# A change to a kernel

A Trainium2 kernel in raw Bass. Each change is traced through the code before it is run; then its result is given, and at the end why.

## The inputs

From the reference program:

~~~python
D_MODEL = 1024
BATCH = 1
SEQ = 2048
DEPTH = 1
DEC_BATCH = 8
DEC_SEQ = 4
PAST_LEN = 8192
PAGE_SIZE = 128
N_MIXERS = 4
D_BRANCH = D_MODEL // N_MIXERS
HEAD_DIM = 64
N_HEADS_A = D_BRANCH // HEAD_DIM
N_HEADS_B = D_BRANCH // HEAD_DIM
LORA_W = 64
LORA_A = 64
B_SHIFT_W = 3 * D_BRANCH + LORA_W + LORA_A
RWKV_SPLITS = (D_BRANCH, 2 * D_BRANCH, 3 * D_BRANCH, 3 * D_BRANCH + LORA_W)
POOL_WINDOWS = (2, 4, 8, 16)
N_POOL_GROUPS = len(POOL_WINDOWS)
POOL_GROUP_DIM = D_BRANCH // N_POOL_GROUPS
POOL_BUF = max(POOL_WINDOWS) - 1
CONV_WIDTH = 31
CONV_BUF = CONV_WIDTH - 1
Q_BLOCK = 128
IN_SIZES = (D_BRANCH, D_BRANCH, D_BRANCH, N_HEADS_A, D_BRANCH,
            B_SHIFT_W, D_BRANCH,
            D_BRANCH, D_BRANCH,
            2 * D_BRANCH, D_BRANCH)
D_IN = sum(IN_SIZES)
D_MIX = N_MIXERS * D_BRANCH
RMS_EPS = 1e-6
LN_EPS = 1e-5
GN_EPS = 64e-5
ATTN_SCALE = HEAD_DIM ** -0.5
kernel_name = 'hymba_fox_rwkv7_pool_conformer_step'
~~~

The reference program's inputs, by name, type and shape:

~~~text
x_prompt: float32 [1, 2048, 1024]
x_sample: float32 [8, 4, 1024]
cache_k: float32 [640, 1, 128, 4, 64]
cache_v: float32 [640, 1, 128, 4, 64]
cache_logf: float32 [640, 1, 128, 4]
state_wkv: float32 [8, 1, 4, 64, 64]
state_shift: float32 [8, 1, 896]
state_pool: float32 [8, 1, 15, 256]
state_conv: float32 [8, 1, 30, 256]
page_table: int32 [8, 64]
norm_g: float32 [1, 1024]
w_in: float32 [1, 1024, 3460]
fox_bf: float32 [1, 4]
rw_mu: float32 [1, 896]
rw_w0: float32 [1, 256]
rw_wup: float32 [1, 64, 256]
rw_a0: float32 [1, 256]
rw_aup: float32 [1, 64, 256]
rw_kk: float32 [1, 256]
rw_ka: float32 [1, 256]
rw_rk: float32 [1, 4, 64]
rw_gn_g: float32 [1, 256]
rw_gn_b: float32 [1, 256]
pool_w: float32 [1, 4, 64, 64]
pool_scale: float32 [1, 256]
conv_w: float32 [1, 31, 256]
conv_b: float32 [1, 256]
ln_g: float32 [1, 256]
ln_b: float32 [1, 256]
pw_out: float32 [1, 256, 256]
w_out: float32 [1, 1024, 1024]
final_norm_g: float32 [1024]
~~~

## The kernel

This version passes the check below. Parts that the changes do not touch are left out, as marked.

~~~python
import concourse.bass as bass
from concourse import mybir
from contextlib import ExitStack, contextmanager
F32 = mybir.dt.float32
BF16 = mybir.dt.bfloat16
I32 = mybir.dt.int32
ALU = mybir.AluOpType
ACT = mybir.ActivationFunctionType
AX = mybir.AxisListType
P = 128
D_MODEL, SEQ, DEC_BATCH, DEC_SEQ = 1024, 2048, 8, 4
SMP = DEC_BATCH * DEC_SEQ
T_ALL = SEQ + SMP
KT = D_MODEL // P
TT = SEQ // P
# ... lines 16 to 20 left out
UC0, U1D, U2D, GC0, R0, K0, V0, WA, GD0, KA, QA, GA, GB0 = 0, 2, 4, 6, 8, 10, 12, 14, 15, 17, 19, 21, 23
N_SLOTS = len(SLOT_COLS)
COL_VF, VF = 512, 260
X_SEEN = (32, 16, 16, 16, 32)
MIX_A, MIX_B, MIX_C, MIX_D = 0, 2, 4, 6
# ... lines 26 to 38 left out
PAGE, N_PAGES = 128, 64
# ... lines 40 to 44 left out
CH = 64
# ... lines 46 to 48 left out
PARS = 2 * NROW + 15 + 240 + 480 + 56
class Chain:
    def __init__(self, eng, sem):
        self.eng, self.sem, self.base, self.n = eng, sem, 0, 0
# ... lines 53 to 69 left out
def build(nc, I, O):
    ctx = ExitStack()
    with ctx:
# ... lines 73 to 75 left out
        def sem(name):
            return ctx.enter_context(nc.semaphore(name))
        zsD = nc.dram_tensor("zsD", [DEC_SEQ, 2, DEC_BATCH * P], F32, kind="Internal").ap()
        ncD = nc.dram_tensor("ncD", [4, SEQ], F32, kind="Internal").ap()
        zT = nc.dram_tensor("zT", [N_SLOTS, P, T_ALL], F32, kind="Internal").ap()
        psum = ctx.enter_context(nc.psum_tensor("psum", [P, 8, 512], F32))
        mixT = nc.dram_tensor("mixT", [8, P, T_ALL], F32, kind="Internal").ap()
# ... lines 83 to 89 left out
        pwo = sb("pwo", [P, 2, 256])
        lora = sb("lora", [P, 2, 256])
# ... lines 92 to 98 left out
        pars = sb("pars", [P, PARS])
# ... lines 100 to 104 left out
        HT = KT * T_ALL
        ARENA = 26200
        big = sb("big", [P, HT + ARENA])
        def area(off, *shape):
            n = 1
            for d in shape:
                n *= d
            a = big[:, off:off + n]
            assert off + n <= HT + ARENA
            if len(shape) == 2:
                a = a.rearrange("p (a b) -> p a b", a=shape[0])
            if len(shape) == 3:
                a = a.rearrange("p (a b c) -> p a b c", a=shape[0], b=shape[1])
            return a
# ... lines 119 to 156 left out
        x_in = [sem(f"x_in{c}") for c in range(CHUNKS)]
# ... lines 158 to 164 left out
        vf_evac = sem("vf_evac")
# ... lines 166 to 172 left out
        z_stored = [sem("z_stored0"), sem("z_stored1")]
        dve_chain = sem("dve_chain")
        consts_in = sem("consts_in")
        c_in = sem("c_in")
# ... lines 177 to 183 stand in the diff
        small_mm = sem("small_mm")
        small_read = sem("small_read")
# ... lines 186 to 207 left out
        st_stored = sem("st_stored")
# ... lines 209 to 212 left out
                return 10 + 2 * (g - 9)
            return 20 + g - 19
# ... lines 215 to 221 stand in the diff
        def blocks(j):
            return j // 8 + 1
        def width(j, c):
            return min(512, P * (j // 2 + 1) - 512 * c)
        first_block = [sum(blocks(x) for x in range(j)) for j in range(len(ITEMS) + 1)]
# ... lines 227 to 237 left out
        lo = area(HT + 25306, TT + 1, 4)
# ... lines 239 to 249 left out
        ck_in = [sem("ck_in0"), sem("ck_in1")]
# ... lines 251 to 253 left out
        nl_ready = sem("nl_ready")
# ... lines 255 to 260 left out
        ga_in = sem("ga_in")
        f_pad = sem("f_pad")
        s_mm = sem("s_mm")
        s_max = sem("s_max")
        p_ready = sem("p_ready")
        p_tr = sem("p_tr")
        pT_ready = sem("pT_ready")
        o_mm = sem("o_mm")
# ... lines 269 to 275 stand in the diff
        def part(base, off, *shape):
            n = 1
# ... lines 278 to 333 left out
        gn_sq_ready = sem("gn_sq_ready")
        gn_pre = sem("gn_pre")
# ... lines 336 to 346 stand in the diff
        sel4 = aux[0:4, 66:98]
        ones_a = area(HT + 25768, P)
        s_new = area(HT + 25896, SMP)
        m33 = area(HT + 25928, KSTEPS + 1)
# ... lines 351 to 365 left out
        gate_s = sb("gate_s", [P, 2, SMP])
        pidx = sb("pidx", [P, DEC_BATCH * DT], I32)
# ... lines 368 to 374 stand in the diff
        v_in = [sem(f"v_in{n}") for n in range(NSLOT)]
        sc_mm = sem("sc_mm")
        sc_read = sem("sc_read")
        qbd_ready = sem("qbd_ready")
        pids_in = sem("pids_in")
# ... lines 380 to 382 left out
        D0 = {n: per_pair[old] * NPAIR for n, old in again.items()}
# ... lines 384 to 398 left out
        def _(sp):
            def x_load(c):
                sp.dma_start(hT[:, :, c * CW:(c + 1) * CW], I['xT'][c]).then_inc(x_in[c], 16)
            def weights(n):
                if n >= 3:
                    sp.wait_ge(z_mm, max(10, 5 * (n - 1)))
                sp.dma_start(wbuf[:, n % 2], I['w_slots'][n]).then_inc(w_in[n % 2], 16)
            xp = I['x_prompt'][0]
            xs = I['x_sample'].rearrange("b t d -> (b t) d")
            sp.dma_start(hT[:, 0:4, 0:CW], I['xT'][0][:, 0:4, :]).then_inc(x_in[0], 16)
# ... lines 409 to 413 left out
            sp.dma_start(w_third, I['w_slots'][2]).then_inc(x_in[CHUNKS - 1], 16)
            for n in range(3, 7):
                weights(n)
            sp.dma_start(pidx[:, :], I['v_index']).then_inc(rows_in, 16)
            sp.dma_start(lidx[:, :], I['logf_index']).then_inc(rows_in, 16)
# ... lines 419 to 423 left out
            sp.dma_start(wvf, I['w_vf']).then_inc(pars_in, 16)
            sp.dma_start(dmask, I['diag_mask']).then_inc(rows_in, 16)
            sp.dma_start(rw_masks, I['rw_masks']).then_inc(rows_in, 16)
            sp.dma_start(bf_b, I['fox_bf'].to_broadcast([P, 4])).then_inc(rows_in, 16)
            sp.dma_start(aux[:, :], I['aux']).then_inc(rows_in, 16)
            sp.wait_ge(v_spread, 16 * DEC_SEQ)
            sp.dma_start(s_wkv[0], I['state_T']).then_inc(s_in, 16)
            for i in range(DEC_SEQ):
                sp.dma_start(v_row[i], zsD[i].unsqueeze(1).to_broadcast([2, 64, 1024])).then_inc(x_in[i], 16)
            for u in range(2):
                sp.wait_ge(z_stored[u], 16 * (11 - u))
            for t in range(2):
                sp.dma_start(qT_s[:, t, :], zT[QA + t][:, SEQ:T_ALL]).then_inc(a_in, 16)
                sp.dma_start(kT_s[:, t, :], zT[KA + t][:, SEQ:T_ALL]).then_inc(a_in, 16)
            sp.wait_ge(s_done, 1)
            sp.dma_start(O['wkvT_sample'], s_wkv[0]).then_inc(wkv_stored, 16)
            sp.wait_ge(wkv_stored, 16)
# ... lines 441 to 497 stand in the diff
            sp.wait_ge(sc_mm, KSTEPS)
            sp.wait_ge(wkv_copied, 1)
            sp.dma_start(O['wkv_prompt'][0, 0].rearrange("h v k -> v h k"), wkv_o[:, :].rearrange("p (h k) -> p h k", h=4)).then_inc(wkv_stored, 16)
            for t in range(2):
                sp.dma_start(g_rkk[:, t, :], rkk[t]).then_inc(gn_in, 16)
                sp.dma_start(g_v[:, t, :], rkv[4 + t]).then_inc(gn_in, 16)
                sp.wait_ge(z_stored[1 - t], 16 * (12 + t))
                sp.dma_start(gate_b[:, t, :], zT[GB0 + t]).then_inc(gn_in, 16)
            def out_weights(e):
                sp.dma_start(wo[e], I['w_out'][0, e * P:(e + 1) * P, :]).then_inc(wo_in, 16)
            for e in range(4):
                out_weights(e)
            def mix_load(T, n=P):
                u, c = T % 2, T * P
                if T < TT:
# ... lines 513 to 518 stand in the diff
                out_weights(e)
            sp.wait_ge(wkv_stored, 32)
# ... lines 521 to 525 left out
            sp.dma_start(gf[:, :], I['final_norm_g'].unsqueeze(0).to_broadcast([P, D_MODEL])).then_inc(pids_in, 16)
            def y_out(rows, u, n=P):
                sp.dma_start(rows, yb[0:n, u, :]).then_inc(kv_stored[u], 16)
            yp = O['y_prompt'][0]
# ... lines 530 to 551 left out
        def _(pool):
# ... lines 553 to 562 left out
            g.memset(lora[:], 0.0).then_inc(made, 1)
# ... lines 564 to 566 left out
            for q in range(4):
                t, h = q // 2, q % 2
                pool.dma_start(pw_diag[h * 64:h * 64 + 64, t, h * 64:h * 64 + 64], I['pool_w'][0, q]).then_inc(consts_in, 16)
            pool.dma_start(pwo[:, :, :], I['pw_out'][0].rearrange("(t p) o -> p t o", p=P)).then_inc(consts_in, 16)
            pool.dma_start(lora[0:64, 0, :], I['rw_wup'][0]).then_inc(consts_in, 16)
            pool.dma_start(lora[64:P, 1, :], I['rw_aup'][0]).then_inc(consts_in, 16)
# ... lines 573 to 579 left out
            def z_ready(slot):
                pool.wait_ge(z_stored[slot % 2], 16 * (slot // 2 + 1))
            def load_ext(dst, slot, buf, width, s):
                z_ready(slot)
                pool.dma_start(dst[:, buf:buf + SEQ], zT[slot][:, 0:SEQ]).then_inc(s, 16)
                pool.dma_start(history(dst, buf + SEQ, width)[:, :, buf:buf + DEC_SEQ], samples(zT[slot])).then_inc(s, 16)
# ... lines 586 to 589 left out
            for t in range(2):
                z_ready(U2D + t)
                pool.dma_start(u2d[:, t, :], zT[U2D + t]).then_inc(d_in, 16)
            pool.wait_ge(glu_ready, 6)
            for t in range(2):
                pool.dma_start(O['poolE'][t], ext_c[:, t, SEQ:POOL_EXT]).then_inc(out_stored, 16)
                pool.dma_start(O['convE'][t], ext_d[:, t, SEQ:CONV_EXT]).then_inc(out_stored, 16)
            pool.wait_ge(pooled_ready, 2)
            for t in range(2):
                z_ready(GC0 + t)
                pool.dma_start(gate_c[:, t, :], zT[GC0 + t]).then_inc(gc_in, 16)
            pool.wait_ge(small_read, reads_through(9))
            for t in range(2):
                pool.dma_start(mixT[MIX_C + t], pooled[:, t, :]).then_inc(mix_stored, 16)
# ... lines 604 to 614 left out
            for t in range(2):
                z_ready(GD0 + t)
                pool.dma_start(gate_d[:, t, :], zT[GD0 + t]).then_inc(gd_in, 16)
            pool.wait_ge(small_read, reads_through(29))
            for t in range(2):
                pool.dma_start(mixT[MIX_D + t], conv[:, t, :]).then_inc(mix_stored, 16)
# ... lines 621 to 651 left out
        def _(pe):
# ... lines 653 to 737 left out
            def value_rows(n):
# ... lines 739 to 743 left out
                else:
                    pe.wait_ge(vf_evac, n - CHUNKS + 1)
# ... lines 746 to 780 left out
            def turn_forget(first):
                if first:
                    pe.wait_ge(made, IDENT)
                    pe.wait_ge(vf_evac, TT + 1)
                    pe.wait_ge(nl_ready, 1)
# ... lines 786 to 826 left out
            def scores(j, c):
                i, pr = ITEMS[j]
# ... lines 829 to 848 left out
            def values(j, c):
                pr = ITEMS[j][1]
# ... lines 851 to 856 stand in the diff
                                                probsT[h][:, k * P:(k + 1) * P], start=(k == 0), stop=(k == j // 2),
# ... lines 858 to 863 stand in the diff
                for c in todo[0:2]:
                    scores(j + 1, c)
                if j > 0:
                    values(j - 1, blocks(j - 1) - 1)
                for c in range(blocks(j)):
                    turn(j, c)
                    if c == 0:
                        for x in todo[2:]:
# ... lines 872 to 877 stand in the diff
            G = ((0, 1), (2, 3))
            XB, SB_, OB = (4, 5), 6, 6
            def mm(out, l, r, start=True, stop=True):
                return nc.tensor.matmul(out, l, r, start=start, stop=stop, skip_group_check=True)
            def rwkv_pair(i, u, first):
# ... lines 883 to 979 left out
                def local(s):
                    at('tr', s + 1)
                    at('q', s + 1)
                    for t in range(2):
                        for n in range(2):
                            for hh in range(2):
                                for c in range(2):
                                    h = 2 * t + hh
                                    last = mm(psum[halves[hh], G[s][c], t * CH:(t + 1) * CH], tok[s][halves[c], 1, hc[h]] if n == 0 else sol[s][halves[c], h, CH:P],
# ... lines 989 to 995 stand in the diff
                tail(0)
                grams(1)
                tail(1)
                keys(0)
# ... lines 1000 to 1004 left out
                square(1, 0)
# ... lines 1006 to 1017 stand in the diff
                queries(1)
# ... lines 1019 to 1021 left out
            def carry(i, before, j):
# ... lines 1023 to 1026 left out
                if j < 4:
# ... lines 1028 to 1037 left out
                    for t in range(2):
                        for hh in range(2):
                            last = mm(psum[halves[hh], SB_, t * CH:(t + 1) * CH], trans[s][halves[hh], 2 * t + c, :], state[halves[hh], u * 4 + j, t * CH:(t + 1) * CH])
# ... lines 1041 to 1044 left out
                for s in range(2):
                    for t in range(2):
                        for c in range(2):
                            for hh in range(2):
# ... lines 1049 to 1068 stand in the diff
                rwkv_pair(i, 0, False)
                rwkv_pair(i, 1, False)
            for j in range(5):
                carry(NPAIR // 2, -1, j)
            pe.wait_ge(sc_read, KSTEPS)
            for ct in range(4):
                mm(psum[32 * ct:32 * ct + 32, 7, 0:SMP], sel4, nc_s[:, :], True, False)
            for n in range(4):
                e, pr = n // 2, n % 2
                for ct in range(4):
                    b = 2 * ct + e
                    last = mm(psum[32 * ct:32 * ct + 32, 7, 0:SMP], qbd[:, pr, b * 32:(b + 1) * 32], kT_s[:, pr, :], False, n == 3)
            last.then_inc(D['new_mm'], 1)
            pe.wait_ge(R['st'], 8 * NPAIR)
# ... lines 1083 to 1179 left out
        def _(act):
            act.dma_start(hT[:, 4:8, 0:CW], I['xT'][0][:, 4:8, :]).then_inc(x_in[0], 16)
# ... lines 1182 to 1215 left out
            def a_(out, in_, f, s, **kw):
                nc.scalar.activation(out, in_, f, **kw).then_inc(s, 1)
# ... lines 1218 to 1287 left out
            for n in range(19, 24):
                for c in range(CHUNKS):
# ... lines 1290 to 1294 left out
                    if n == 22 and c == 1:
# ... lines 1296 to 1299 left out
                        for i in range(DEC_SEQ):
                            act.dma_start(zsD[i].rearrange("h (b x) -> b h x", x=P), pars[i:SMP:DEC_SEQ, 339:595].rearrange("b (h x) -> b h x", h=2)).then_inc(v_spread, 16)
# ... lines 1302 to 1317 left out
            def soft(j, h):
                n = P * (j // 2 + 1)
                if h == 0:
                    act.wait_ge(s_max, j + 1)
                a_(rows_[j % 2][h][:, 0:n], rows_[j % 2][h][:, 0:n], ACT.Exp, p_ready, bias=nb[:, j % 2, h:h + 1], accum_out=lsum[:, j % 2, h:h + 1])
# ... lines 1323 to 1327 left out
                    act.wait_ge(p_tr, 2 * b + h + 1)
                    nc.scalar.copy(probsT[h][:, c * 512:c * 512 + width(j, c)], psum[:, 4 + h, 0:width(j, c)]).then_inc(pT_ready, 1)
# ... lines 1330 to 1338 stand in the diff
                    if more and c == min(1, blocks(j) - 1):
                        soft(j + 1, 0)
# ... lines 1341 to 1400 left out
            def probs_turned(blk):
                act.wait_ge(D['pT_tr'], D0['pT_tr'] + blk + 1)
                for hf in range(2):
                    x = blk * 1024 + hf * 512
                    nc.scalar.copy(scores_[:, x:x + 512], psum[:, 6 + hf, :]).then_inc(D['pT'], 1)
# ... lines 1406 to 1436 left out
        def _(dve):
            ch = Chain(dve, dve_chain)
            v = nc.vector
            dve.wait_ge(x_in[0], 32)
# ... lines 1441 to 1527 left out
            for n in range(7):
# ... lines 1529 to 1536 left out
                v.scalar_tensor_tensor(o[:, 0:SHIFT_EXT - 1], o[:, 0:SHIFT_EXT - 1], par7[:, 8 + n:9 + n],
                                       e[:, 1:SHIFT_EXT], ALU.mult, ALU.add).then_inc(sh_done, 1)
# ... lines 1539 to 1604 left out
            v.memset(vtok[:, TT, 256:VF], 0.0).then_inc(f_pad, 1)
# ... lines 1606 to 1609 left out
            for i in range(DEC_SEQ):
                dve.wait_ge(x_in[i], X_SEEN[i] + 16)
# ... lines 1612 to 1626 left out
            dve.wait_ge(vf_evac, TT + 1)
            v.tensor_tensor(lx, vtok[:, :, 256:VF], bf_b.unsqueeze(1).to_broadcast([P, TT + 1, 4]), ALU.add).then_inc(f_pre, 1)
# ... lines 1629 to 1631 left out
            v.tensor_tensor(lx, la, lx, ALU.subtract).then_inc(nl_ready, 1)
            dve.wait_ge(nl_ready, 1)
            v.tensor_scalar(lo, lx, -1.0, None, ALU.mult).then_inc(nl_ready, 1)
            dve.wait_ge(made, ONES_A)
            for n in range(4):
                if n in (0, 3):
                    dve.wait_ge(f_tr, n // 3 + 1)
                ch.link(v.tensor_tensor_scan(nc_[:, n * 512:(n + 1) * 512], ones_a[0:4, 0:1].to_broadcast([4, 512]), psum[0:4, 5 + n % 3, :],
                                             0.0 if n == 0 else nc_[:, n * 512 - 1:n * 512], ALU.mult, ALU.add))
# ... lines 1641 to 1644 left out
            for i in range(1, DEC_SEQ):
                ch.link(v.tensor_tensor(samples(nc_)[:, :, i], samples(nc_)[:, :, i - 1], fs[:, :, i], ALU.add))
            v.tensor_copy(nc_s[:, :], nc_[:, SEQ:T_ALL]).then_inc(f_copied, 1)
            dve.wait_ge(f_copied, 2)
            dve.sem_inc(nc_ready, 1)
            def diagonal(j):
# ... lines 1651 to 1657 stand in the diff
                b, w, last = first_block[j] + c, width(j, c), c == blocks(j) - 1
                if c == 0 and j == 1:
                    for u in range(2):
                        dve.wait_ge(z_stored[u], 16 * (13 - u))
# ... lines 1662 to 1664 left out
                for h in range(2):
                    row, bank = rows_[j % 2][h][:, c * 512:c * 512 + w], psum[:, 2 * (b % 2) + h, 0:w]
# ... lines 1667 to 1679 left out
            def negate(j):
# ... lines 1681 to 1687 left out
                v.tensor_scalar(nb[:, j % 2, :], mxd[:, j % 2, :], -1.0, None, ALU.mult).then_inc(s_max, 1)
            def scale_rows(j):
                dve.wait_ge(p_ready, 2 * j + 2)
                ch.link(v.reciprocal(linv[:, j % 2, :], lsum[:, j % 2, :]))
                for h in range(2):
# ... lines 1693 to 1703 stand in the diff
                    ch.link(v.memset(scores_[:, 0:1], 0.0))
                x = 1 + n * 1024
                ch.link(v.tensor_tensor_scan(scores_[:, x:x + 1024], ones_a[:, 0:1].to_broadcast([P, 1024]), scores_[:, x:x + 1024],
                                             0.0 if n == 0 else scores_[:, x - 1:x], ALU.mult, ALU.add))
            def decode_queries():
                ch.link(v.memset(qbd[:, :, :], 0.0))
                for h in range(4):
                    pr, hs = h // 2, slice((h % 2) * CH, (h % 2) * CH + CH)
                    to = qbd[hs, pr, :].rearrange("p (c e x) -> p c e x", c=4, e=2)
                    of = qT_s[hs, pr, :].rearrange("p (c e q) -> p c e q", c=4, e=2)
                    for e in range(2):
                        x = e * 16 + h * 4
                        ch.mark(v.tensor_copy(to[:, :, e, x:x + 4], of[:, :, e, :]))
                ch.join()
                dve.sem_inc(qbd_ready, 1)
            dve.wait_ge(ck_in[0], 16)
            for j in range(-1, len(ITEMS)):
                if j + 1 < len(ITEMS):
                    diagonal(j + 1)
                    for c in range(blocks(j + 1)):
# ... lines 1724 to 1742 stand in the diff
                def at(n, k, back=False):
                    if back and first:
# ... lines 1745 to 1747 left out
                def heads4(bank):
                    return psum[:, bank, 0:256].rearrange("p (h c) -> p h c", h=4)
                def masked_m():
                    at('gm_mm', 1)
                    at('sq_mm', 10, back=True)
                    for s in range(2):
                        v.tensor_tensor(mpow[s][:, 0].rearrange("p (t b) c -> p b t c", b=2), psum[:, XB[0]:XB[1] + 1, s * P:(s + 1) * P].rearrange("p b (t c) -> p b t c", t=2),
                                        mask_m[:, :].unsqueeze(1).unsqueeze(1).to_broadcast([P, 2, 2, CH]), ALU.mult).then_inc(R['gm'], 1)
                def masked(s):
                    at('gram', s + 1)
                    at('o1_mm', s + 1, back=True)
                    for b in range(2):
                        v.tensor_tensor(gmx[s][:, b::2, 0:4, :].rearrange("p t (n a) c -> p t n (a c)", n=2), psum[:, G[s][b], :].rearrange("p (t n c) -> p t n c", t=2, n=2),
                                        mask[:, :, :].rearrange("p a c -> p (a c)").unsqueeze(1).unsqueeze(1).to_broadcast([P, 2, 2, P]), ALU.mult).then_inc(R['gb'], 1)
                def first_inverse(s):
                    at('gb', 2 * s + 2)
                    at('x_mm', s + 1, back=True)
                    v.tensor_tensor(tinv[s][:, 0], gmx[s][:, :, 1, :], id64[:, :].unsqueeze(1).to_broadcast([P, 4, CH]), ALU.add).then_inc(R['tt0'], 1)
# ... lines 1766 to 1768 left out
                def inverse(s, l):
# ... lines 1770 to 1774 left out
                    v.tensor_tensor(tinv[s][:, l % 2], tinv[s][:, (l - 1) % 2], heads4(XB[s]), ALU.add).then_inc(R['tt'], 1)
# ... lines 1776 to 1784 left out
                def increments():
                    at('d_mm', 1)
                    at('pcur', 1)
                    v.tensor_tensor(d_st[:, :, :].rearrange("p c (n k) -> p c n k", n=4), psum[:, XB[0]:XB[1] + 1, 0:256].rearrange("p c (n k) -> p c n k", n=4),
                                    pcur[:, :, :].unsqueeze(3).to_broadcast([P, 2, 4, CH]), ALU.mult).then_inc(R['d'], 1)
                tail = (lambda j: None) if first else (lambda j: carry(i, u - 1, j))
                masked_m()
                tail(0)
                masked(0)
# ... lines 1794 to 1814 stand in the diff
                    queries(s)
                increments()
            def carry(i, before, j):
# ... lines 1818 to 1821 left out
                if j < 4:
# ... lines 1823 to 1825 left out
                    to = u * 4 + j + 1 if j < 3 else (1 - u) * 4
                    for t in range(2):
                        ts, c, n = slice(t * CH, (t + 1) * CH), j % 2, j // 2 * 2 + t
                        v.scalar_tensor_tensor(state[:, to, ts], psum[:, SB_, ts], pcur[:, c, n:n + 1], d_st[:, c, n * CH:(n + 1) * CH], ALU.mult, ALU.add).then_inc(R['st'], 1)
                    return
# ... lines 1831 to 1837 stand in the diff
                                    o_loc[s][:, :, :], ALU.add).then_inc(R['o'], 1)
            rwkv_pair(0, 0, True)
            rwkv_pair(0, 1, False)
            for i in range(1, NPAIR // 2):
                rwkv_pair(i, 0, False)
                rwkv_pair(i, 1, False)
            for j in range(5):
                carry(NPAIR // 2, -1, j)
# ... lines 1846 to 1850 left out
            dve.wait_ge(sc_read, KSTEPS)
# ... lines 1852 to 1854 left out
            for g, (t, cs) in enumerate(pieces):
                dve.wait_ge(gn_mm, g + 1)
                v.scalar_tensor_tensor(o_rw[:, t, cs], psum[:, g % 4, 0:CW], -1.0 / 64, o_rw[:, t, cs], ALU.mult, ALU.add).then_inc(gn_read, 1)
# ... lines 1858 to 1865 left out
            for c in range(CHUNKS):
# ... lines 1867 to 1874 left out
                for t in range(2):
                    v.scalar_tensor_tensor(o_rw[:, t, cs], o_rw[:, t, cs], par[:, t, PGB:PGB + 1], gate_b[:, t, cs], ALU.add, ALU.mult).then_inc(mixb_ready, 1)
# ... lines 1877 to 1892 left out
            dve.wait_ge(pids_in, 32)
            def residual(T, n=P):
# ... lines 1895 to 1898 left out
                v.tensor_tensor(row, row, psum[0:n, 2 * u:2 * u + 2, :].rearrange("p a b -> p (a b)"), ALU.add).then_inc(D['y_sum'], 1)
# ... lines 1900 to 1914 left out
            for T in range(TT):
                residual(T)
                if T == TT - 1:
                    final(T)
                    keep_values(DEC_BATCH - 1)
                    outputs_of(DEC_BATCH - 1)
                else:
# ... lines 1922 to 1928 stand in the diff
            final(TT, SMP)
OUTS = [('y_prompt', (1, 2048, 1024)), ('y_sample', (8, 4, 1024)),
        ('kT', (2, 128, 2080)), ('v_prompt', (1, 1, 2048, 4, 64)), ('logf_prompt', (1, 1, 2048, 4)),
        ('wkv_prompt', (1, 1, 4, 64, 64)), ('v_sample', (8, 1, 4, 4, 64)), ('logf_sample', (8, 1, 4, 4)),
        ('wkvT_sample', (128, 1024)), ('shiftE', (7, 128, 1 + SMP)), ('poolE', (2, 128, POOL_BUF + DEC_BATCH * POOL_S)),
        ('convE', (2, 128, CONV_BUF + DEC_BATCH * CONV_S))]
RESULTS = ('y_prompt', 'y_sample', 'k_prompt', 'v_prompt', 'logf_prompt', 'wkv_prompt', 'shift_prompt', 'pool_prompt', 'conv_prompt',
           'k_sample', 'v_sample', 'logf_sample', 'wkv_sample', 'shift_sample', 'pool_sample', 'conv_sample')
def kernel(**inputs):
# ... lines 1938 to 1941 left out
    arrays, I = {}, {}
    given = dict(inputs)
    keys = np.asarray(given.pop('cache_k'))[:, 0, ::-1].reshape(-1, PAGE, 2, 2, 64)
# ... lines 1945 to 1971 left out
    pages = np.asarray(given.pop('page_table')).astype(np.int32)
# ... lines 1973 to 1976 left out
    for name, a in given.items():
        a = np.ascontiguousarray(a)
        arrays["in_" + name] = a
        I[name] = nc.dram_tensor("in_" + name, a.shape, mybir.dt.from_np(a.dtype), kind="ExternalInput").ap()
    O = {n: nc.dram_tensor("out_" + n, s, F32, kind="ExternalOutput").ap() for n, s in OUTS}
# ... lines 1982 to 1986 left out
    keys = np.ascontiguousarray(out['kT'].reshape(256, T_ALL).T)
# ... lines 1988 to 1996 left out
~~~

## The check

Each version is built for the chip and then run in the instruction-level simulator with its race detector on. The run must end, and the outputs must be finite and agree with the reference within bounds. A version can fail by a data race, a semaphore race, a deadlock, NaN or inf, wrong values, a read of memory that it has not written, or a refusal by the build. The simulator fills memory that was never written with NaN and refuses most reads of bytes that still belong to an earlier tile.

## Change 1, to the kernel above

~~~diff
--- before.py
+++ after.py
@@ -177,7 +177,6 @@
         d_in = sem("d_in")
         pooled_ready = sem("pooled_ready")
         gc_in = sem("gc_in")
-        gates = sem("gates")
         glu_ready = sem("glu_ready")
         conv_done = sem("conv_done")
         gd_in = sem("gd_in")
@@ -215,7 +214,7 @@
         kq = area(HT + 13010, 2, 2, T_ALL)
         wvf = area(HT + 21330, KT, VF)
         vtok = area(HT + 8590, TT + 1, VF)
-        gate_a = area(12480, 2, T_ALL)
+        gate_a = [pars[:, 99 + n * P:99 + (n + 1) * P] for n in range(4)]
         rows_ = [[area(h * SEQ, SEQ) for h in range(2)], [zst[:, h, 0:SEQ] for h in range(2)]]
         probsT = (wbuf[:, :, :, :].rearrange("p a b c -> p (a b c)"), area(10240, SEQ))
         ITEMS = [(i, pr) for i in range(TT) for pr in range(2)]
@@ -269,7 +268,7 @@
         s_read = sem("s_read")
         scaled = sem("scaled")
         o_read = sem("o_read")
-        mixa_stored = sem("mixa_stored")
+        mixa_stored = [sem("mixa_stored0"), sem("mixa_stored1")]
         RHO, ALP, KTI, BTI, VAL = 0, 2, 4, 6, 8
         PW, NPAIR = 2 * P, TT // 2
         rin = area(0, 2, 10, PW)
@@ -336,11 +335,16 @@
         gn_root = sem("gn_root")
         mixb_ready = sem("mixb_ready")
         NSLOT, NRING, KSTEPS = 4, 3, 32
+        KEYS_AT = (6, 8, 10, 12, 14, 16, 18, 20, 22, 24, 25, 26, 27, 28, 29, 30)
+        SUMS_AT = (3, 11, 17, 19, 21, 23, 25, 27)
+        KEARLY = len(KEYS_AT)
+        KPAIR = (KSTEPS - KEARLY) // NPAIR
         scores_ = area(HT, 8193)
         k_ring = [x.rearrange("p (b i r c) -> p b i r c", b=DEC_BATCH, i=2, r=2)
                   for x in (area(HT + 17448, 4096), area(HT + 21544, 4096), zst[:, :, :].rearrange("p a b -> p (a b)")[:, 0:4096])]
         v_slot = area(HT + 17448, NSLOT, KV_ROW)
-        qbd = area(HT + 13010, 2, DEC_BATCH * 32)
+        qbd = lora
+        k_early = area(12480, 4096).rearrange("p (b i r c) -> p b i r c", b=DEC_BATCH, i=2, r=2)
         aux = area(HT + 25640, P)
         head_of, flip_of = aux[:, 0:1], aux[:, 1:2]
         nmask, sel = aux[:, 2:34], aux[:, 34:66].rearrange("p (e x) -> p e x", e=2)
@@ -368,7 +372,9 @@
         lidx = sb("lidx", [P, N_PAGES], I32)
         pidf = sb("pidf", [P, DEC_BATCH * DT])
         lidf = sb("lidf", [P, N_PAGES])
-        pids = area(HT + 14216, DEC_BATCH * N_PAGES)[0:1].bitcast(I32)
+        pids = pwo[0:1, :, :].rearrange("p t o -> p (t o)").bitcast(I32)
+        gate_in = [(x_in[n], X_SEEN[n] + 16) for n in range(4)]
+        k_early_in, K_EARLY0 = x_in[4], X_SEEN[4]
         idx_ready = sem("idx_ready")
         lf_in = sem("lf_in")
         k_in = [sem(f"k_in{n}") for n in range(NRING)]
@@ -441,57 +447,78 @@
             for t in range(2):
                 for m, first in ((0, KA), (1, QA)):
                     sp.dma_start(kq[:, m, t, :], zT[first + t]).then_inc(kq_in, 16)
+            sp.dma_start(pids[:, :], I['page_order'].rearrange("t b -> (t b)").unsqueeze(0)).then_inc(pids_in, 16)
+            def gate_load(j):
+                i, pr = ITEMS[j]
+                sp.dma_start(gate_a[j % 4], zT[GA + pr][:, i * P:(i + 1) * P]).then_inc(gate_in[j % 4][0], 16)
+            def gate_store(j):
+                i, pr = ITEMS[j]
+                sp.wait_ge(o_read, j + 1)
+                sp.dma_start(mixT[MIX_A + pr][:, i * P:(i + 1) * P], gate_a[j % 4]).then_inc(mixa_stored[j % 2], 16)
+                if j + 3 < len(ITEMS):
+                    if j > 0:
+                        sp.wait_ge(mixa_stored[1 - j % 2], 16 * ((j + 1) // 2))
+                    gate_load(j + 3)
+            for t in range(2):
+                sp.wait_ge(z_stored[1 - t], 16 * (11 + t))
+            for t in range(2):
+                sp.dma_start(gate_s[:, t, :], zT[GA + t][:, SEQ:T_ALL]).then_inc(ga_in, 16)
+            for j in range(3):
+                gate_load(j)
             sp.wait_ge(nc_ready, 1)
             sp.dma_start(ncD, nc_[:, 0:SEQ]).then_inc(nc_kept, 16)
             sp.wait_ge(nc_kept, 16)
             sp.dma_start(ck_first, ncD[:, 0:512].unsqueeze(0).to_broadcast([P, 4, 512])).then_inc(ck_in[0], 16)
             sp.wait_ge(z_mm, 5 * N_SLOTS)
-            for t in range(2):
-                sp.wait_ge(z_stored[1 - t], 16 * (11 + t))
-                sp.dma_start(gate_a[:, t, 0:512], zT[GA + t][:, 0:512]).then_inc(ga_in, 16)
             sp.dma_start(ck_rest, ncD[:, 512:SEQ].unsqueeze(0).to_broadcast([P, 4, SEQ - 512])).then_inc(ck_in[1], 16)
-            for t in range(2):
-                sp.dma_start(gate_a[:, t, 512:], zT[GA + t][:, 512:]).then_inc(ck_in[1], 16)
-            sp.wait_ge(o_read, 12)
-            for t in range(2):
-                sp.dma_start(O['kT'][t], zT[KA + t]).then_inc(st_stored, 16)
-            sp.wait_ge(vf_evac, TT + 1)
-            sp.dma_start(O['v_prompt'][0, 0].rearrange("(n p) h d -> p n (h d)", p=P), vtok[:, 0:TT, 0:256]).then_inc(st_stored, 16)
-            sp.dma_start(O['v_sample'].rearrange("b l t h d -> (b l t) (h d)"), vtok[0:SMP, TT, 0:256]).then_inc(st_stored, 16)
-            sp.wait_ge(nl_ready, 2)
-            sp.dma_start(O['logf_prompt'][0, 0].rearrange("(n p) h -> p n h", p=P), lo[:, 0:TT, :]).then_inc(st_stored, 16)
-            sp.dma_start(O['logf_sample'].rearrange("b l t h -> (b l t) h"), lo[0:SMP, TT, :]).then_inc(st_stored, 16)
-            sp.dma_start(O['shiftE'], zT[R0:R0 + 7, :, SEQ - 1:T_ALL]).then_inc(st_stored, 16)
-            sp.wait_ge(st_stored, 16 * 7)
-            sp.wait_ge(s_max, len(ITEMS))
-            sp.dma_start(pids[:, :], I['page_order'].rearrange("t b -> (t b)").unsqueeze(0)).then_inc(pids_in, 16)
             sp.wait_ge(pids_in, 16)
             def key_pages(k):
-                if k >= NRING:
+                if k < KEARLY:
+                    if k > 0:
+                        sp.wait_ge(sc_mm, k)
+                elif k - KEARLY >= NRING:
                     sp.wait_ge(sc_mm, k - NRING + 1)
                 _, pages = nc.values_load_multi_w_load_instructions(
                     pids[0:1, k * 16:(k + 1) * 16], engines=[mybir.EngineType.SP],
                     skip_runtime_bounds_check_because="page_table holds page numbers of the cache by its definition")
+                to, s = (k_early, k_early_in) if k < KEARLY else (k_ring[(k - KEARLY) % NRING], k_in[(k - KEARLY) % NRING])
                 for n, page in enumerate(pages):
-                    sp.dma_start(k_ring[k % NRING][:, n % DEC_BATCH, n // DEC_BATCH, :, :], I['k_pages'][bass.ds(page, 1)].rearrange("o p r c -> (o p) r c")).then_inc(k_in[k % NRING], 16)
+                    sp.dma_start(to[:, n % DEC_BATCH, n // DEC_BATCH, :, :], I['k_pages'][bass.ds(page, 1)].rearrange("o p r c -> (o p) r c")).then_inc(s, 16)
+            for j in range(len(ITEMS) - 2):
+                if j == 2:
+                    key_pages(0)
+                if j in KEYS_AT and KEYS_AT.index(j) + 1 < KEARLY:
+                    key_pages(KEYS_AT.index(j) + 1)
+                gate_store(j)
+                if j == 11:
+                    for t in range(2):
+                        sp.dma_start(O['kT'][t], zT[KA + t]).then_inc(st_stored, 16)
+                    sp.wait_ge(vf_evac, TT + 1)
+                    sp.dma_start(O['v_prompt'][0, 0].rearrange("(n p) h d -> p n (h d)", p=P), vtok[:, 0:TT, 0:256]).then_inc(st_stored, 16)
+                    sp.dma_start(O['v_sample'].rearrange("b l t h d -> (b l t) (h d)"), vtok[0:SMP, TT, 0:256]).then_inc(st_stored, 16)
+                    sp.wait_ge(nl_ready, 2)
+                    sp.dma_start(O['logf_prompt'][0, 0].rearrange("(n p) h -> p n h", p=P), lo[:, 0:TT, :]).then_inc(st_stored, 16)
+                    sp.dma_start(O['logf_sample'].rearrange("b l t h -> (b l t) h"), lo[0:SMP, TT, :]).then_inc(st_stored, 16)
+                    sp.dma_start(O['shiftE'], zT[R0:R0 + 7, :, SEQ - 1:T_ALL]).then_inc(st_stored, 16)
+            sp.wait_ge(st_stored, 16 * 7)
+            sp.wait_ge(s_max, len(ITEMS))
             def pair_load(n):
                 u = n % 2
                 sp.dma_start(rin[:, u, 0:8, :], rwS.rearrange("m t p c -> p (m t) c")[:, :, n * PW:(n + 1) * PW]).then_inc(r_in[u], 16)
                 sp.dma_start(rin[:, u, 8:10, :], rkv[4:6].rearrange("t p c -> p t c")[:, :, n * PW:(n + 1) * PW]).then_inc(r_in[u], 16)
-            key_pages(0)
+            key_pages(KEARLY)
             sp.wait_ge(p_tr, 2 * first_block[len(ITEMS) - 1])
             pair_load(0)
             sp.wait_ge(p_tr, 2 * first_block[len(ITEMS)])
-            key_pages(1)
-            sp.wait_ge(o_read, len(ITEMS))
+            key_pages(KEARLY + 1)
+            gate_store(len(ITEMS) - 2)
+            gate_store(len(ITEMS) - 1)
             pair_load(1)
-            for t in range(2):
-                sp.dma_start(mixT[MIX_A + t][:, 0:SEQ], gate_a[:, t, 0:SEQ]).then_inc(mixa_stored, 16)
-            key_pages(2)
+            key_pages(KEARLY + 2)
             for n in range(NPAIR):
-                for j in range(4):
-                    if n * 4 + j + NRING < KSTEPS:
-                        key_pages(n * 4 + j + NRING)
+                for j in range(KPAIR):
+                    if KEARLY + n * KPAIR + j + NRING < KSTEPS:
+                        key_pages(KEARLY + n * KPAIR + j + NRING)
                 if n + 2 < NPAIR:
                     sp.wait_ge(R['q'], 2 * n + 2)
                     pair_load(n + 2)
@@ -513,6 +540,8 @@
                     sp.dma_start(mt[u][:, 0:2, 0:n], mixT[MIX_A:MIX_A + 2].rearrange("e p t -> p e t")[:, :, c:c + n]).then_inc(q_in[u], 16)
                 sp.dma_start(mt[u][:, 2:6, 0:n], mixT[MIX_C:MIX_D + 2].rearrange("e p t -> p e t")[:, :, c:c + n]).then_inc(q_in[u], 16)
             sp.wait_ge(D['new_mm'], D0['new_mm'] + 1)
+            for u in range(2):
+                sp.wait_ge(mixa_stored[u], 8 * len(ITEMS))
             mix_load(0)
             sp.wait_ge(gn_mm, 4 * CHUNKS)
             for e in range(4, 8):
@@ -851,6 +880,8 @@
                 pe.wait_ge(pT_ready, 2 * (first_block[j] + c) + 2)
                 if c == 0 and j >= 2:
                     pe.wait_ge(o_read, j - 1)
+                if c == 0 and j - 1 in KEYS_AT:
+                    pe.wait_ge(sc_read, KEYS_AT.index(j - 1) + 1)
                 for k in range(4 * c, 4 * c + width(j, c) // P):
                     for h in range(2):
                         last = nc.tensor.matmul(psum[h * 64:h * 64 + 64, 6 + j % 2, 0:P], vtok[:, k, (2 * pr + h) * 64:(2 * pr + h + 1) * 64],
@@ -858,6 +889,23 @@
                                                 tile_position=(0, h * 64), skip_group_check=True)
                 if c == blocks(j) - 1:
                     last.then_inc(o_mm, 1)
+            def key_step(k, bank, pages):
+                if k > 0:
+                    pe.wait_ge(sc_read, k)
+                for n in range(4):
+                    e, pr = n // 2, n % 2
+                    for ct in range(4):
+                        b = 2 * ct + e
+                        last = nc.tensor.matmul(psum[32 * ct:32 * ct + 32, bank, 0:256].rearrange("p (i c) -> p i c", i=2), qbd[:, pr, b * 32:(b + 1) * 32],
+                                                pages[:, b, :, pr, :], start=(n == 0), stop=(n == 3), skip_group_check=True)
+                last.then_inc(sc_mm, 1)
+            def early_keys(j):
+                k = KEYS_AT.index(j)
+                if k == 0:
+                    pe.wait_ge(qbd_ready, 1)
+                pe.wait_ge(k_early_in, K_EARLY0 + 256 * (k + 1))
+                pe.wait_ge(o_read, j)
+                key_step(k, 6 + (j + 1) % 2, k_early)
             scores(0, 0)
             for j in range(len(ITEMS)):
                 todo = list(range(blocks(j + 1))) if j + 1 < len(ITEMS) else []
@@ -872,6 +920,8 @@
                             scores(j + 1, x)
                     else:
                         values(j, c - 1)
+                if j in KEYS_AT:
+                    early_keys(j)
             values(len(ITEMS) - 1, blocks(len(ITEMS) - 1) - 1)
             halves = [slice(0, CH), slice(CH, P)]
             hc = [slice(h * CH, (h + 1) * CH) for h in range(4)]
@@ -989,7 +1039,11 @@
                                               gmx[s][halves[c], h, 2 if n == 0 else 0, :], n == 0, n == 1)
                     last.then_inc(R['o1_mm'], 1)
                 def keys(j):
-                    key_step((2 * i + u) * 4 + j)
+                    n = (2 * i + u) * KPAIR + j
+                    if n == 0:
+                        pe.wait_ge(o_read, len(ITEMS))
+                    pe.wait_ge(k_in[n % NRING], 256 * (n // NRING + 1))
+                    key_step(KEARLY + n, 7, k_ring[n % NRING])
                 tail = (lambda j: None) if first else (lambda j: carry(i, u - 1, j))
                 grams_m()
                 grams(0)
@@ -1006,12 +1060,11 @@
                 tail(4)
                 keys_values(0)
                 keys_values(1)
-                keys(1)
                 for l in range(1, 6):
                     square(0, l)
                     square(1, l)
-                    if l in (2, 4):
-                        keys(1 + l // 2)
+                    if l == 2:
+                        keys(1)
                 solve(0)
                 solve(1)
                 queries(0)
@@ -1049,20 +1102,6 @@
                                 x = s * 256 + t * P + c * CH
                                 last = mm(psum[halves[hh], OB, x:x + CH], state[halves[hh], u * 4 + 2 * s + c, t * CH:(t + 1) * CH], qT_r[s][halves[hh], t, c * CH:(c + 1) * CH])
                 last.then_inc(R['o2_mm'], 1)
-            def key_step(k):
-                if k == 0:
-                    pe.wait_ge(qbd_ready, 1)
-                    pe.wait_ge(o_read, len(ITEMS))
-                pe.wait_ge(k_in[k % NRING], 256 * (k // NRING + 1))
-                if k > 0:
-                    pe.wait_ge(sc_read, k)
-                for n in range(4):
-                    e, pr = n // 2, n % 2
-                    for ct in range(4):
-                        b = 2 * ct + e
-                        last = mm(psum[32 * ct:32 * ct + 32, 7, 0:256].rearrange("p (i c) -> p i c", i=2), qbd[:, pr, b * 32:(b + 1) * 32],
-                                  k_ring[k % NRING][:, b, :, pr, :], n == 0, n == 3)
-                last.then_inc(sc_mm, 1)
             rwkv_pair(0, 0, True)
             rwkv_pair(0, 1, False)
             for i in range(1, NPAIR // 2):
@@ -1330,9 +1369,6 @@
             for h in range(2):
                 soft(0, h)
             for j in range(len(ITEMS)):
-                if j == 8:
-                    act.wait_ge(ck_in[1], 48)
-                    a_(gate_s[:, :, :], gate_a[:, :, SEQ:T_ALL], ACT.Copy, gates)
                 more = j + 1 < len(ITEMS)
                 for c in range(blocks(j)):
                     turned(j, c)
@@ -1651,7 +1687,7 @@
                 i, pr = ITEMS[j]
                 c, x = i // 4, i % 4 * P
                 if j == 8:
-                    dve.wait_ge(ck_in[1], 48)
+                    dve.wait_ge(ck_in[1], 16)
                 ch.link(v.tensor_tensor(ck_diag[:, j % 2], decays(c)[:, 2 * pr:2 * pr + 2, x:x + P], dmask.unsqueeze(1).to_broadcast([P, 2, P]), ALU.add))
             def row_max(j, c):
                 i, pr = ITEMS[j]
@@ -1693,11 +1729,16 @@
                     v.tensor_scalar(diag[:, j % 2, h, :], ident[:, :], linv[:, j % 2, h:h + 1], None, ALU.mult).then_inc(scaled, 1)
             def finish(j):
                 i, pr = ITEMS[j]
-                gate = gate_a[:, pr, i * P:(i + 1) * P]
                 dve.wait_ge(o_mm, j + 1)
-                if j == 0:
-                    dve.wait_ge(ga_in, 32)
-                v.tensor_tensor(gate, psum[:, 6 + j % 2, 0:P], gate, ALU.mult).then_inc(o_read, 1)
+                dve.wait_ge(gate_in[j % 4][0], gate_in[j % 4][1] + 16 * (j // 4 + 1))
+                v.tensor_tensor(gate_a[j % 4], psum[:, 6 + j % 2, 0:P], gate_a[j % 4], ALU.mult).then_inc(o_read, 1)
+            def key_scores(k, bank):
+                dve.wait_ge(sc_mm, k + 1)
+                x = scores_[:, k * 256:(k + 1) * 256]
+                v.tensor_tensor_reduce(x, psum[:, bank, 0:256], x, 1.0, 0.0, ALU.add, ALU.max, m33[:, k:k + 1]).then_inc(sc_read, 1)
+            def early_scores(j):
+                if j in KEYS_AT:
+                    key_scores(KEYS_AT.index(j), 6 + (j + 1) % 2)
             def forget_sums(n):
                 if n == 0:
                     dve.wait_ge(lf_in, 16 * N_PAGES)
@@ -1724,19 +1765,18 @@
                         row_max(j + 1, c)
                         if j >= 1 and c == min(1, blocks(j + 1) - 1):
                             finish(j - 1)
+                            early_scores(j - 1)
                     negate(j + 1)
                     scale_rows(j + 1)
-                    if 20 <= j < 28:
-                        forget_sums(j - 20)
+                    if j == 1:
+                        decode_queries()
+                    if j in SUMS_AT:
+                        forget_sums(SUMS_AT.index(j))
                 else:
                     v.memset(state[:, 0, :], 0.0).then_inc(state_zero, 1)
-                    decode_queries()
                     finish(j - 1)
+                    early_scores(j - 1)
             finish(len(ITEMS) - 1)
-            def key_scores(k):
-                dve.wait_ge(sc_mm, k + 1)
-                x = scores_[:, k * 256:(k + 1) * 256]
-                v.tensor_tensor_reduce(x, psum[:, 7, 0:256], x, 1.0, 0.0, ALU.add, ALU.max, m33[:, k:k + 1]).then_inc(sc_read, 1)
             XB, SB_, OB = (4, 5), 6, 6
             G = ((0, 1), (2, 3))
             def rwkv_pair(i, u, first):
@@ -1794,21 +1834,20 @@
                 tail(1)
                 masked(1)
                 first_inverse(0)
-                key_scores((2 * i + u) * 4)
+                key_scores(KEARLY + (2 * i + u) * KPAIR, 7)
                 tail(2)
                 power(0, 0)
                 first_inverse(1)
                 tail(3)
                 power(1, 0)
                 tail(4)
-                key_scores((2 * i + u) * 4 + 1)
                 for l in range(1, 6):
                     for s in range(2):
                         if l < 5:
                             power(s, l)
                         inverse(s, l)
-                    if l in (2, 4):
-                        key_scores((2 * i + u) * 4 + 1 + l // 2)
+                    if l == 2:
+                        key_scores(KEARLY + (2 * i + u) * KPAIR + 1, 7)
                 at('st', 8, back=True)
                 v.tensor_copy(pcur[:, :, :].rearrange("p c (s t) -> p c s t", s=2), pend[:, :, bass.ds(i * 8 + 4 * u, 4)].rearrange("p t (s c) -> p c s t", s=2)).then_inc(R['pcur'], 1)
                 for s in range(2):
@@ -1831,7 +1870,6 @@
                 at('o2_mm', 1)
                 at('o1', 2)
                 if isinstance(i, int) and i == 0 and before == 0:
-                    dve.wait_ge(mixa_stored, 32)
                     ch.mark(v.tensor_copy(o_rw[:, :, SEQ:T_ALL], o_smp[:, :, :]))
                 for s in range(2):
                     v.tensor_tensor(o_rw[:, :, bass.ds(i * (4 * P) + (2 * before + s) * P, P)], psum[:, OB, s * 256:(s + 1) * 256].rearrange("p (t c) -> p t c", t=2),
@@ -1922,7 +1960,7 @@
                     final(T)
                     finished(T)
             dve.wait_ge(D['o'], D0['o'] + 4 * DEC_BATCH)
-            dve.wait_ge(gates, 1)
+            dve.wait_ge(ga_in, 32)
             dve.wait_ge(D['y_mm'], D0['y_mm'] + TT - 1)
             v.tensor_tensor(mt[0][:, 0:2, 0:SMP], o_s[:, :, :], gate_s[:, :, :], ALU.mult).then_inc(mixas_ready, 1)
             residual(TT, SMP)
~~~

### Trace

1. Hunks in order, without judgement.
- `gates` is dropped. `gate_a` becomes four 128-column slots in `pars[:, 99:611]`. `mixa_stored` becomes two semaphores.
- `KEYS_AT` (16 entries), `SUMS_AT` (8), `KEARLY`=16 and `KPAIR`=2 are new. `qbd` moves to `lora`, `k_early` takes `area(12480, 4096)`, and `pids` moves to `pwo` row 0.
- `gate_in` reuses `x_in[0..3]`; `k_early_in` reuses `x_in[4]`.
- SP: per-item gate loads and stores, `gate_s` by DMA on `ga_in`, early `key_pages`, output stores at j=11, and new `mixa_stored` waits before `mix_load(0)`.
- PE: `key_step` takes a bank; `early_keys(j)` uses bank `6 + (j + 1) % 2`; `values` gains a `sc_read` wait; RWKV keeps two steps per pair.
- ACT: the `gate_s` copy goes. DVE: `ck_in[1]` 48 becomes 16; `finish`, `early_scores`, `decode_queries` at j=1, and earlier `forget_sums`; the `mixa_stored` wait goes; `gates` becomes `ga_in` 32.

2. Sizes. `qbd` needs 2 × 8 × 32 = 2 × 256, exactly `lora`. `pids` needs 8 × 64 = 512 words, exactly one row of `pwo`. `k_early` is 8·2·2·128 = 4096 and ends at 16576, below HT = 8 × 2080 = 16640. `gate_a[3]` ends at column 611.

3. Do the gate slots hit live `pars` data? PARS is `2*NROW + 15 + 240 + 480 + 56`. The ACT staging at column 339 fits 99 + 240, so 99 is the end of parameters and 15 columns, with 240 + 480 matching pool and conv histories (8·15·2, 8·30·2). The zsD DMAs read 339:595, and SP has passed `sp.wait_ge(v_spread, 16 * DEC_SEQ)`. The copies out of the histories are in omitted lines. SP also passed `s_done` and late `z_stored` counts, so no printed reader remains.

4. Can the reused `x_in` counts meet an old wait? `v_row[i]` brings `x_in[i]` to X_SEEN+16, which DVE waits for before the decode ends in `s_done`. SP waits `s_done` before any gate load. `finish(0)` waits 32+16+16 = 64, the first gate load exactly. `x_in[4]` starts at 32, and sixteen page DMAs add 256; `early_keys` waits 32+256(k+1). The next batch needs `sc_mm >= k`, issued after PE consumed the former one, so two batches never share the count.

5. Gate ring by hand. Loads 0, 1, 2 come first. Store 0 waits `o_read` 1 and then loads 3 in a fresh slot. Store 1 waits `mixa_stored[0] >= 16` and loads 4 in slot 0, whose store was number 0. At j=11 the wait is `mixa_stored[0] >= 96`: six even stores 0..10, after which 14 goes to slot 2, last stored by item 10. At j=28 the load is 31; the last three stores load nothing. Each semaphore ends at 16·16 = 256 = 8·32, the value awaited before `mix_load(0)`.

6. Are GA slots stored before they are read? Slot 21 is the eleventh odd slot and slot 22 the twelfth even one; the loop waits `z_stored[1]` 176 and `z_stored[0]` 192. Both precede the `gate_s` and slot loads. DVE reads `gate_s` after `ga_in` 32, which has just two increments.

7. Banks. `early_keys(6)` writes bank 7, last used by `values(5)`; `pe.wait_ge(o_read, j)` with 6 means `finish(5)` has read it. `values(7, 0)` writes bank 7 next and waits `sc_read >= 1`. `values(6)` accumulates in bank 6, which is another bank, so a start flag cannot clear its bits. At j=24, 25 the steps k=9, 10 use banks 7 and 6 with waits on `sc_read` 9 and 10. At j=30 bank 7 is used, and `values(31, 0)` waits 16. RWKV's first step waits `o_read` 32 before bank 7. The Trainium skill's PSUM page makes bank sharing by two engines an error, and these waits keep them apart.

8. Does the loop lock? DVE iteration 7 runs `row_max(8, 0)` and `(8, 1)`, `finish(6)`, then `early_scores(6)`. PE ran `early_keys(6)` at the end of iteration 6, needing only `finish(5)` from DVE iteration 6. PE iteration 7 issues scores(8, 0..1) and the last values(6) before anything that needs `sc_read` 1. At j=31 DVE's else branch runs `finish(30)`, then `early_scores(30)`, without needing values(31). No cycle.

9. SP against this. `key_pages(0)` comes at j=2, with pages for k=0 needed at PE j=6. At j=6 SP waits `sc_mm` 1 for `key_pages(1)`; gates 7 and 8 are already loaded, so PE and DVE reach that step without SP. At j=24, 25 batch 10 is fetched after sc_mm 10 and used one item later. `key_pages(15)` comes at j=29; gates 30 and 31 were loaded at stores 27 and 28, so waiting `s_max` 32 next blocks nobody.

10. `k_early` space: SP has waited `z_mm` 125 and `o_read` 2 before writing, later than the old gate load there. The removed DVE `mixa_stored` wait guarded this area for `o_rw`. Does another reader remain? DVE passed `sc_mm` 16 in `early_scores(30)`, after the last PE read. It closes.

11. Forget sums before scores. Sum m covers indexes through 1024(m+1); step k needs through 256k+255, so sum k//4. Steps 0, 4, 8, 12 run in iterations 7, 15, 23, 28; sums 0..3 in 3, 11, 17, 19; sums 4..7 by 27, before RWKV. Sum m+1 starts from `scores_[1024(m+1)]`, altered only by step 4(m+1), which is later. Between a scan and its reader stand further `ch.link` operations; `Chain`'s body is omitted. The pool gather feeding `lf_in` is also omitted, so its ability to finish by j=3 is not visible.

12. RWKV ring. Steps 16, 17, 18 load rings 0, 1, 2. Step 19 waits `sc_mm` 17, the end of step 16; n=15 is the last, waiting 256·6 on ring 0, which received n=0, 3, ..., 15, six batches. Pair 0 uses 16 and 17, both already issued, before SP needs its `sc_mm` 18. DVE's two `key_scores` match PE's two `keys`.

13. `decode_queries` at j=1 reads `qT_s` with no `a_in` wait inside. No DVE wait on `a_in` is printed; the old placement also relied on an order made outside the function. `lora`'s PE reads precede attention matmuls whose completion DVE has already seen, and matmuls complete in order. `m33` at HT+25928 is written from iteration 7 instead of after attention; what else lies there is not printed.

14. Other removed waits: `ck_in[1]` now gets one DMA, and 16 is awaited. The moved output stores still total seven, and 112 is awaited before the rings overwrite `kq`, `lo` and later areas. `pwo` loses its PE readers before slot 20 as far as the order shows.

15. Every printed count, bank and ring closes. The riskiest new access is the key result in the idle output bank, closed by `pe.wait_ge(o_read, j)` and the `sc_read` wait in `values`. The remaining risk is hidden: `a_in`, `lf_in`, `m33`, and aliases of `lora`, `pwo` and `pars`. The forecast is a pass.

Verdict before the run: it passes the check (chance of passing: 75 in 100).

### Result

The version passed the check.

## Why change 1 passed

A near version failed with a semaphore race:

~~~text
SemaphoreRace: SP (I-152) waits for semaphore $191 mixa_stored >= 16, which can be met by SP (I-147) (incremented it to 16) and also by SP (I-150) (incremented it to 32): on hardware the wait may pass after either.
~~~

From that version to this one:

~~~diff
--- before.py
+++ after.py
@@ -178,5 +178,4 @@
         pooled_ready = sem("pooled_ready")
         gc_in = sem("gc_in")
-        gates = sem("gates")
         glu_ready = sem("glu_ready")
         conv_done = sem("conv_done")
@@ -270,5 +269,5 @@
         scaled = sem("scaled")
         o_read = sem("o_read")
-        mixa_stored = sem("mixa_stored")
+        mixa_stored = [sem("mixa_stored0"), sem("mixa_stored1")]
         RHO, ALP, KTI, BTI, VAL = 0, 2, 4, 6, 8
         PW, NPAIR = 2 * P, TT // 2
@@ -456,8 +455,8 @@
                 i, pr = ITEMS[j]
                 sp.wait_ge(o_read, j + 1)
-                sp.dma_start(mixT[MIX_A + pr][:, i * P:(i + 1) * P], gate_a[j % 4]).then_inc(mixa_stored, 16)
+                sp.dma_start(mixT[MIX_A + pr][:, i * P:(i + 1) * P], gate_a[j % 4]).then_inc(mixa_stored[j % 2], 16)
                 if j + 3 < len(ITEMS):
                     if j > 0:
-                        sp.wait_ge(mixa_stored, 16 * j)
+                        sp.wait_ge(mixa_stored[1 - j % 2], 16 * ((j + 1) // 2))
                     gate_load(j + 3)
             for t in range(2):
@@ -542,5 +541,6 @@
                 sp.dma_start(mt[u][:, 2:6, 0:n], mixT[MIX_C:MIX_D + 2].rearrange("e p t -> p e t")[:, :, c:c + n]).then_inc(q_in[u], 16)
             sp.wait_ge(D['new_mm'], D0['new_mm'] + 1)
-            sp.wait_ge(mixa_stored, 16 * len(ITEMS))
+            for u in range(2):
+                sp.wait_ge(mixa_stored[u], 8 * len(ITEMS))
             mix_load(0)
             sp.wait_ge(gn_mm, 4 * CHUNKS)
~~~

The easiest place to break was the slot-reuse wait in `gate_store`. Store j is already queued when SP waits for store j-1 before `gate_load(j + 3)`.

The near version counted both on one semaphore. At j=1 it waited `mixa_stored >= 16`. The message names two increments that can meet it: I-147 (to 16) and I-150 (to 32). These are stores 0 and 1, since only `gate_store` raises that semaphore and they are its first two increments. The chip rule agrees: with two DMAs in flight on one semaphore, the later one's engine completions can fill the earlier one's count. Slot 0 could then be reloaded while its store still reads it, wherever the packets of the two do not share a ring.

Here the store counts on `mixa_stored[j % 2]` and the wait is `sp.wait_ge(mixa_stored[1 - j % 2], 16 * ((j + 1) // 2))`. At j=1 that is 16 on semaphore 0, which only store 0 has incremented. At j=28 it is 224 on semaphore 1, from odd stores 1 to 27. The value always equals every increment issued on that semaphore so far, so none can substitute for another.

Stores 29 and 31 can overlap on semaphore 1, but the only later wait on each semaphore is 256, the full total. The rule comes from the message and from the Trainium skill's DMA page ("One semaphore per in-flight slot, not one per stream").

The trace in hindsight. Step 5 decided it: 16 at j=1, 96 at j=11 and 256 at the end all recount correctly. It treated the wait as slot reuse, however, and never asked whether store j's own increment could meet it, which is exactly what failed in the near version. Step 3 (pool and conv histories in `pars`), step 10 (where `o_rw` lies) and step 14 (readers of `pwo`) rest on left-out lines or inference. Steps 11 and 13 left `lf_in`, `a_in`, the `ch.link` body and `m33` open; the pass settles these for the simulated run, not for the chip.

To carry over. When a ring of DMAs waits for the previous transfer after the next is already issued, check that each increment already issued on that semaphore is either counted in the awaited value or ordered after the increments that it counts; alternating two semaphores achieves this when at most the last two transfers are in flight at such a wait.
